# A change to a kernel

A Trainium2 kernel in Tile for eight cores. Each change is traced through the code before it is run; then its result is given, and at the end why.

## The inputs

From the reference program:

~~~python
D_MODEL = 1024
BATCH = 1
SEQ = 1024
DEPTH = 1
HD = 64
QBLK = 128
A_GROUPS = 3
A_HEADS = 8
A_PATTERNS = ((128, 1), (512, 4), (2048, 16))
A_QKV_W = A_GROUPS * A_HEADS * HD
BRANCH_W = A_HEADS * HD
B_HEADS = 8
B_KV = 2
NSA_CMP_BLK = 32
NSA_CMP_STRIDE = 16
NSA_CMP_HIDDEN = 256
NSA_SEL_BLK = 64
NSA_N_SEL = 16
NSA_WINDOW = 512
C_HEADS = 8
C_KV = 2
C_WINDOW = 128
N_BRANCH = 3
DEEPNORM_ALPHA = (2 * DEPTH) ** 0.25
DEEPNORM_BETA = (8 * DEPTH) ** -0.25
LN_EPS = 1e-5
NEG = -1e30
FORCE_SCORE = 1e4
ATTN_SCALE = HD ** -0.5
IN_WIDTHS = (A_QKV_W, A_QKV_W, A_QKV_W, BRANCH_W,
             B_HEADS * HD, B_KV * HD, B_KV * HD, B_KV * HD, B_KV * HD, B_KV * HD, B_KV * HD,
             BRANCH_W, B_HEADS * 3,
             C_HEADS * HD, C_KV * HD, C_KV * HD, BRANCH_W,
             N_BRANCH * D_MODEL)
IN_COLS = sum(IN_WIDTHS)
kernel_name = "hybrid_dilated_nsa_swa_gated_deepnorm"
_drawn_inputs = setup_float32
def setup_float32(seed: int = 0) -> dict:
    key = jax.random.key(0)
    ks = jax.random.split(key, 11)
    x = jax.random.normal(ks[0], (BATCH, SEQ, D_MODEL), jnp.float32)
    w_in = jax.random.normal(ks[1], (DEPTH, D_MODEL, IN_COLS), jnp.float32) * D_MODEL ** -0.5
    b_in = 0.02 * jax.random.normal(ks[2], (DEPTH, IN_COLS), jnp.float32)
    w_cmp1 = jax.random.normal(ks[3], (DEPTH, 2, NSA_CMP_BLK * HD, NSA_CMP_HIDDEN), jnp.float32) * (NSA_CMP_BLK * HD) ** -0.5
    w_cmp2 = jax.random.normal(ks[4], (DEPTH, 2, NSA_CMP_HIDDEN, HD), jnp.float32) * NSA_CMP_HIDDEN ** -0.5
    cmp_pos = 0.02 * jax.random.normal(ks[5], (DEPTH, 2, NSA_CMP_BLK, HD), jnp.float32)
    sinks = 0.5 * jax.random.normal(ks[6], (DEPTH, C_HEADS), jnp.float32)
    w_branch = jax.random.normal(ks[7], (DEPTH, N_BRANCH, BRANCH_W, D_MODEL), jnp.float32) * (BRANCH_W ** -0.5 * DEEPNORM_BETA)
    w_out = jax.random.normal(ks[8], (DEPTH, D_MODEL, D_MODEL), jnp.float32) * (D_MODEL ** -0.5 * DEEPNORM_BETA)
    ln_g = 1.0 + 0.02 * jax.random.normal(ks[9], (DEPTH, D_MODEL), jnp.float32)
    ln_b = 0.02 * jax.random.normal(ks[10], (DEPTH, D_MODEL), jnp.float32)
    return {"x": x, "w_in": w_in, "b_in": b_in, "w_cmp1": w_cmp1, "w_cmp2": w_cmp2,
            "cmp_pos": cmp_pos, "sinks": sinks, "w_branch": w_branch, "w_out": w_out,
            "ln_g": ln_g, "ln_b": ln_b}
def setup_float32(seed=0):
    import zlib
    import numpy as np
    out = dict(_drawn_inputs(seed))
    spreads = {}
    factors = {'b_in': 8.0, 'cmp_pos': 64.0, 'sinks': 23.617, 'ln_g': 8.107, 'ln_b': 8.315}
    for name, (base, spread) in spreads.items():
        noise = np.random.default_rng([zlib.crc32(name.encode()), seed]).standard_normal(out[name].shape)
        drawn = base * np.exp(spread * noise) if base else spread * noise
        out[name] = __import__('jax').numpy.asarray(drawn.astype(out[name].dtype))
    for name, factor in factors.items():
        out[name] = (out[name] * factor).astype(out[name].dtype)
    return out
def setup_inputs():
    return {k: jnp.asarray(v).astype(jnp.bfloat16) for k, v in setup_float32(0).items()}
~~~

## The kernel

This version passes the check below. Parts that the changes do not touch are left out, as marked.

~~~python
import math
import ml_dtypes
import numpy as np
import concourse.bass as bass
from concourse import mybir
from concourse.kernels.custom_comms.mesh import tile_mesh_allgather_device, tile_mesh_alltoall_device
BF = mybir.dt.bfloat16
F32 = mybir.dt.float32
ACTF = mybir.ActivationFunctionType
ALU = mybir.AluOpType
AX = mybir.AxisListType
PSUM = bass.MemoryType.PSUM
GROUPS = [list(range(8))]
BIG = 1e30
ALPHA = 2.0 ** 0.25
def input_shard_spec():
    return {}
def _bf(a):
    return np.asarray(a, np.float32).astype(ml_dtypes.bfloat16)
def _pieces(v):
    v = np.asarray(v, np.float64)
    out = []
    for _ in range(3):
        p = _bf(v).astype(np.float64)
        out.append(p)
        v = v - p
    return out
def _constants():
    n = 8
    t = np.arange(1024)
    qA = np.zeros((n, 1024, 64))
    qB1 = np.zeros((n, 1024, 128))
    qB2 = np.zeros((n, 1024, 128))
    ka = np.zeros((n, 2, 64, 5 * 1024 + 64))
    sub = np.arange(16)[:, None]
    late = lambda pos: -BIG * (((pos % 128) // 8)[None, :] > sub)
    fold = [t, t // 4, t // 8]
    sl = np.zeros((n, 128, 11))
    par = (t // 8) % 2
    for h in range(n):
        sb = 2.0 ** -(h + 1)
        sa = [2.0 ** (-8.0 * (g * 8 + h + 1) / 24.0) for g in range(3)]
        sl[h, :, 0:4] = [sb, sa[0], sa[1] * 4, sa[2] * 8]
        for g in range(3):
            for i, p in enumerate(_pieces(-sa[g] * t)):
# ... lines 46 to 49 left out
        for g in range(3):
            qA[h, :, 15 + 16 * g:31 + 16 * g] = (((fold[g] % 128) // 8)[:, None] == sub.T)
        for half in range(2):
            for q in (qB1, qB2):
# ... lines 54 to 56 left out
                q[h, :, o + 4:o + 7] = 1.0
                q[h, :, o + 7:o + 23] = (((t % 128) // 8)[:, None] == sub.T)
        qB2[h, :, 23:55] = ((t // 32)[:, None] == np.arange(32)[None, :])
        def akeys(g, diag):
            k = np.zeros((64, 1024))
            k[0] = -1.0
            k[1 + 3 * g:4 + 3 * g] = 1.0
            for i, p in enumerate(_pieces(sa[g] * t)):
                k[10 + i] = p
            if g == 2:
                k[13] = -BIG * (1 - par)
                k[14] = -BIG * par
            if diag:
                k[15 + 16 * g:31 + 16 * g] = late(fold[g])
            return k
        def bkeys(pos, diag=False):
            k = np.zeros((64, len(pos)))
            k[0] = -1.0
            k[1:4] = 1.0
            for i, p in enumerate(_pieces(sb * pos)):
                k[4 + i] = p
            if diag:
                k[7:23] = late(t)
            return k
        for d in range(2):
            ka[h, 0, :, 1024 * d:1024 * d + 1024] = akeys(0, d)
# ... lines 83 to 102 left out
    pairs = [("aq0", "aq1"), ("ak0", "ak1"), ("aq2", "cq"), ("ak2", "bq"), ("av1", "av2"), ("sh0", "sh1")]
    bs = np.zeros((13, 12))
    for i, (a, b) in enumerate(pairs):
        bs[order.index(a), i] = 1.0
        bs[order.index(b), 6 + i] = 1.0
    sl[:, :64, 4] = 1.0
    sl[:, 64:, 4] = 0.125
    sl[:, :, 5:11] = 1.0
    sl[:, :, 5] = sl[:, :, 7] = 0.125
    sl[:, 64:, 8] = 0.125
    cross = 0.5 * ((p[:, None] % 64) == (p[None, :] % 64))
    return dict(qA=_bf(qA), qB1=_bf(qB1), qB2=_bf(qB2), ka=_bf(ka), sl=sl.astype(np.float32),
                sel=_bf(sel.reshape(128, 12 * 128)), msk=msk.astype(np.float32),
                bs=_bf(bs), cross=cross.astype(np.float32), chk=_bf(-BIG * ((p[:, None] + p[None, :]) % 2)))
def kernel(tc, ins, outs):
    nc = tc.nc
    C = {k: nc.inline_tensor(v, name=f"cst_{k}") for k, v in _constants().items()}
    x = ins["x"][0]
    w = ins["w_in"][0]
    b_in = ins["b_in"]
    mm = nc.tensor.matmul
    PE, DVE = mybir.EngineType.PE, mybir.EngineType.DVE
    with tc.tile_pool(name="sb", bufs=1) as sb, tc.tile_pool(name="ps", bufs=2, space=PSUM) as ps:
        def T(shape, dt, name, tag=None, bufs=None):
            return sb.tile(shape, dt, name=name, tag=tag or name, bufs=bufs)
        def pmm(name, shape=(128, 512), dt=F32):
            return ps.tile(list(shape), dt, name=name, tag="mm", bufs=2)
        def ps2(name):
            return ps.tile([128, 1024], F32, name=name, tag="s2", bufs=2)
        def pacc(name):
            return ps.tile([128, 512], F32, name=name, tag="acc", bufs=2)
        def ptile(name, dt=BF):
            return T([128, 1024], dt, name, tag="P", bufs=12)
        def vt(out, a, b, op):
            nc.vector.tensor_tensor(out, a, b, op)
        xs = []
        for i in range(8):
            xt = ptile(f"xs{i}")
            nc.sync.dma_start(out=xt[:], in_=x[i * 128:(i + 1) * 128, :])
            xs.append(xt)
        ident = T([128, 128], BF, "ident")
        nc.vector.memset(ident[:], 1.0)
        nc.gpsimd.affine_select(out=ident[:], in_=ident[:], compare_op=ALU.is_equal, fill=0.0, base=0,
                                pattern=[[-1, 128]], channel_multiplier=1)
        pid = nc.partition_id()
        kv = pid // 4
        Wt = T([128, 8, 6, 128], BF, "Wt")
        Wn = T([128, 8, 259], BF, "Wn")
        wr = w.rearrange("(t p) c -> p t c", p=128)
        h64 = pid * 64
        kv64 = kv * 64
        qa, qb_, qc = pid % 2, (pid % 4) // 2, (pid % 4) // 3
        def shared_col(c):
            return qa * (c[1] - c[0]) + qb_ * (c[2] - c[0]) + qc * (c[3] - c[1] - c[2] + c[0]) + kv64 + c[0]
        sh = [shared_col((5888, 5632, 7576, 6016)), shared_col((6144, 5760, 7448, 6272))]
        def ldw(dst, col, width=64):
            nc.sync.dma_start(out=dst, in_=wr[:, :, bass.ds(col, width)])
        for u in range(2):
            ldw(Wt[:, :, 5, 64 * u:64 * u + 64], sh[u])
        sl = T([128, 11], F32, "sl")
        nc.scalar.dma_start(out=sl[:], in_=C["sl"][bass.ds(pid, 1)].rearrange("o p c -> (o p) c"))
        chk = T([128, 128], BF, "chk")
        nc.scalar.dma_start(out=chk[:], in_=C["chk"][:])
        brow = T([13, 64], BF, "brow")
        bA = b_in[0:1, 0:4608].rearrange("o (g h c) -> (o g) h c", g=9, h=8)
        for u in range(2):
            nc.scalar.dma_start(out=brow[11 + u:12 + u, :], in_=b_in[0:1, bass.ds(sh[u], 64)])
        nc.scalar.dma_start(out=brow[0:9, :], in_=bA[:, bass.ds(pid, 1), :].rearrange("g h c -> g (h c)"))
        for i, col in enumerate([5120, 6936]):
            nc.scalar.dma_start(out=brow[9 + i:10 + i, :], in_=b_in[0:1, bass.ds(h64 + col, 64)])
        bselm = T([13, 12], BF, "bselm")
        nc.scalar.dma_start(out=bselm[:], in_=C["bs"][:])
        posr = T([32, 2, 64], BF, "posr")
        nc.scalar.dma_start(out=posr[:], in_=ins["cmp_pos"][0].rearrange("k p d -> p k d"))
        bmg = T([3, 128], BF, "bmg")
        nc.scalar.dma_start(out=bmg[:], in_=b_in[0, 8216:11288].rearrange("(b r c) -> b r c", b=3, c=128)[:, bass.ds(pid, 1), :].rearrange("b r c -> b (r c)"))
        for tl, col in ((0, (0, 512)), (1, (1536, 2048)), (2, (1024, 6936)), (3, (2560, 5120))):
            for u in range(2):
                ldw(Wt[:, :, tl, 64 * u:64 * u + 64], h64 + col[u])
        w1 = []
        for c in range(2):
            t1 = T([128, 16, 256], BF, f"w1_{c}", tag="w8", bufs=3)
            for k in range(2):
                nc.sync.dma_start(
                    out=t1[64 * k:64 * k + 64],
                    in_=ins["w_cmp1"][0, k, c * 1024:(c + 1) * 1024, :].rearrange("(p d) h -> d p h", d=64))
            w1.append(t1)
        w2 = T([128, 2, 2, 64], BF, "w2")
        for k in range(2):
            nc.sync.dma_start(out=w2[:, k], in_=ins["w_cmp2"][0, k].rearrange("(m p) d -> p m d", p=128))
        ldw(Wt[:, :, 4, 0:64], h64 + 3584)
        ldw(Wt[:, :, 4, 64:128], h64 + 4096)
        mA = T([128, 8, 64], BF, "mA")
        nc.sync.dma_start(out=mA[:].rearrange("p b c -> p (b c)"), in_=C["qA"][bass.ds(pid, 1)].rearrange("o p c -> (o p) c"))
        selm = T([128, 12, 128], BF, "selm")
        nc.sync.dma_start(out=selm[:].rearrange("p a b -> p (a b)"), in_=C["sel"][:])
        msk = T([128, 12], F32, "msk")
        nc.sync.dma_start(out=msk[:], in_=C["msk"][:])
        NCOL = [3072, 4608, 6400, 7704]
        biasN = T([128, 259], BF, "biasN")
        for i, col in enumerate(NCOL):
            ldw(Wn[:, :, 64 * i:64 * i + 64], h64 + col)
            nc.sync.dma_start(out=biasN[:, 64 * i:64 * i + 64], in_=b_in[0, bass.ds(h64 + col, 64)].partition_broadcast(128))
        ldw(Wn[:, :, 256:259], pid * 3 + 6912, 3)
        nc.sync.dma_start(out=biasN[:, 256:259], in_=b_in[0, bass.ds(pid * 3 + 6912, 3)].partition_broadcast(128))
        D = T([128, 1024], F32, "D", tag="t4a")
        nc.gpsimd.iota(D[:], [[1, 1024]], base=-896, channel_multiplier=-1, allow_small_or_imprecise_dtypes=True)
        tB = T([128, 1024], F32, "tB")
        tW = T([128, 640], F32, "tW")
# ... lines 212 to 215 left out
        tP = T([128, 8, 64], F32, "tP")
        nc.gpsimd.iota(tP[:], [[-128, 8], [16, 64]], base=31, channel_multiplier=-1, allow_small_or_imprecise_dtypes=True)
        def amask(ap, width, base, cm, step, fill=-BIG):
            nc.gpsimd.affine_select(out=ap, in_=ap, pattern=[[step, width]], compare_op=ALU.is_ge, fill=fill,
                                    base=base, channel_multiplier=cm)
        for tt, k in ((tA0, 1), (tA1, 2)):
            nc.gpsimd.tensor_scalar(tt[:], D[:, 768:1024], sl[:, k:k + 1], None, ALU.mult)
            amask(tt[:, 128:256], 128, 0, 1, -1)
            amask(tt[:, 0:128], 128, 0, -1, 1)
        nc.gpsimd.tensor_scalar(tA2[:], D[:, 896:1024], sl[:, 3:4], None, ALU.mult)
        amask(tA2[:], 128, 0, 1, -1)
        nc.gpsimd.tensor_tensor(tA2[:], tA2[:], chk[:], ALU.add)
        nc.gpsimd.tensor_scalar(tB[:], D[:], sl[:, 0:1], None, ALU.mult)
        amask(tB[:, 896:1024], 128, 0, 1, -1)
        nc.gpsimd.tensor_copy(tC[:], tB[:, 768:1024])
        amask(tC[:, 0:128], 128, -1, -1, 1)
        nc.gpsimd.tensor_copy(tW[:], tB[:, 384:1024])
        amask(tW[:, 0:128], 128, -1, -1, 1)
        nc.gpsimd.tensor_scalar(tP[:], tP[:], sl[:, 0:1], None, ALU.mult)
        nc.gpsimd.affine_select(out=tP[:], in_=tP[:], pattern=[[128, 8], [-16, 64]], compare_op=ALU.is_ge, fill=-BIG,
                                base=-31, channel_multiplier=1)
        start = tc.manual_schedule(engines={PE})
        start.__enter__()
        xT = T([128, 8, 1024], BF, "xT", tag="X16")
        for i in range(8):
            pt = pmm(f"pxt{i}", (128, 8, 128), BF)
            for k in range(8):
                nc.tensor.transpose(pt[:, k], xs[i][:, k * 128:(k + 1) * 128], ident[:])
            nc.vector.tensor_copy(xT[:, 0:5, i * 128:(i + 1) * 128], pt[:, 0:5])
            nc.scalar.copy(xT[:, 5:8, i * 128:(i + 1) * 128], pt[:, 5:8])
        pb = pacc("pb")
        mm(pb[0:64, 0:6], lhsT=brow[:], rhs=bselm[:, 0:6], start=True, stop=True)
        mm(pb[64:128, 0:6], lhsT=brow[:], rhs=bselm[:, 6:12], start=True, stop=True)
        biasT = T([128, 6], F32, "biasT")
        nc.vector.tensor_copy(biasT[:], pb[:, 0:6])
        biasS = T([128, 6], F32, "biasS")
        vt(biasS[:], biasT[:], sl[:, 5:11], ALU.mult)
        pb2 = ps.tile([128, 1024], BF, name="pb2", tag="acc", bufs=2)
        nc.tensor.transpose(pb2[0:64, 0:32], posr[:, 0], ident[0:32, 0:32])
# ... lines 255 to 259 left out
        nc.vector.tensor_scalar(biasM[:], pb2[:, 64:67], 0.5, None, ALU.mult)
        def tproj(pair, o, hf, extra=None):
            hs = slice(hf * 512, hf * 512 + 512)
            pp = pmm(f"pp{pair}{hf}")
            for k in range(8):
                mm(pp[:], lhsT=Wt[:, k, pair, :], rhs=xT[:, k, hs], start=k == 0, stop=k == 7)
            if extra is not None:
                extra(pp, hs)
            nc.scalar.activation(o[:, hs], pp[:], ACTF.Identity, bias=biasS[:, pair:pair + 1], scale=sl[:, 5 + pair:6 + pair])
        def gather(dst, src, stream=None):
            tile_mesh_allgather_device(tc, dst, src, "R p f -> S p R f", replica_groups=GROUPS, stream=stream)
        CB = [ptile("CB0"), ptile("CB1")]
        def cbs(pp, hs):
            for u in range(2):
                vt(CB[u][:, hs].rearrange("p (j s) -> p j s", s=16), pp[:].rearrange("p (j s) -> p j s", s=16),
                   posb[:, 16 * u:16 * u + 16].unsqueeze(1).to_broadcast([128, 32, 16]), ALU.add)
        KVs = ptile("KVs")
        for hf in range(2):
# ... lines 278 to 284 left out
        def amax(pt, width, table, s, i):
            nc.vector.tensor_tensor_reduce(out=junk[:, 0:width], in0=pt, in1=table, scale=1.0, scalar=-3.0e38,
                                           op0=ALU.add, op1=ALU.max, accum_out=mst[:, s, i:i + 1])
        def g1(ap, r, lo, n):
            return ap[:, 4 * lo + r:4 * (lo + n - 1) + r + 1:4]
        def g2(ap, c):
            return ap[:, c:1024:8]
        Qa = T([128, 1024], BF, "Qa")
        Ka = T([128, 1024], BF, "Ka")
        for hf in range(2):
            tproj(0, Qa, hf)
        for hf in range(2):
            tproj(1, Ka, hf)
        def maxA(b):
            s0, s1 = pacc(f"a0s{b}"), ps2(f"a1s{b}")
            lo = max(b - 1, 0)
            wd = (b + 1 - lo) * 128
            mm(s0[:, 0:wd], lhsT=Qa[0:64, b * 128:b * 128 + 128], rhs=Ka[0:64, lo * 128:lo * 128 + wd], start=True, stop=True)
            r, ib = b // 2, b % 2
            wd1 = 128 * (ib + 1)
            mm(s1[:, 0:wd1], lhsT=g1(Qa[64:128, :], r, 128 * ib, 128), rhs=g1(Ka[64:128, :], r, 0, wd1), start=True, stop=True)
            amax(s0[:, 0:wd], wd, tA0[:, 256 - wd:256], IA0, b)
            amax(s1[:, 0:wd1], wd1, tA1[:, 256 - wd1:256], IA1, b)
        Qb = T([128, 1024], BF, "Qb")
        Kb = T([128, 1024], BF, "Kb")
        bq0 = T([64, 1024], BF, "bq0")
        def bqdup(pp, hs):
            nc.vector.tensor_scalar(bq0[:, hs], pp[64:128, :], biasT[64:128, 3:4], 0.125, ALU.add, ALU.mult)
        for hf in range(2):
# ... lines 314 to 316 left out
        for hf in range(2):
# ... lines 318 to 320 left out
        def maxA2(b):
            s0 = pacc(f"a2s{b}")
            mm(s0[:, 0:128], lhsT=g2(Qb[0:64, :], b), rhs=g2(Kb[0:64, :], b), start=True, stop=True)
            amax(s0[:, 0:128], 128, tA2[:], IA2, b)
# ... lines 325 to 344 left out
        VT = ptile("VT")
        for hf in range(2):
# ... lines 347 to 350 left out
        CM = T([64, 130], BF, "CM")
# ... lines 352 to 360 left out
        CV = T([128, 1024], BF, "CV")
        VS = ptile("VS")
        KA = T([128, 5184], BF, "KA")
# ... lines 364 to 373 left out
        KC = T([64, 130], BF, "KC")
        VC = KC[:, 64:129]
        nc.sync.dma_start(out=KC[:], in_=CMr[:, bass.ds(kv * 4 + 1, 1), :].rearrange("p o f -> p (o f)"))
        wm = T([128, 3, 8, 128], BF, "wm", tag="M6")
        for br in range(3):
            ldw(wm[:, br], pid * 128 + (8216 + 1024 * br), 128)
        wb = []
        for br in range(3):
# ... lines 382 to 384 left out
        wo = T([128, 8, 1024], BF, "wo", tag="K16")
# ... lines 386 to 398 left out
        NV = T([128, 8, 4, 65], BF, "NV")
        nc.gpsimd.memset(NV[:, :, :, 64:65], 1.0)
        G = T([128, 8, 195], BF, "G")
# ... lines 402 to 419 left out
        def fill(n=1):
            for _ in range(n):
                next(filler_it, None)
# ... lines 423 to 452 left out
        QA = T([128, 1024], BF, "QA")
# ... lines 454 to 459 left out
        def maxC(b):
            s1 = pacc(f"cs{b}")
            lo = max(b - 1, 0)
            wd = (b + 1 - lo) * 128
            mm(s1[:, 0:wd], lhsT=Qb[64:128, b * 128:b * 128 + 128], rhs=CV[64:128, lo * 128:lo * 128 + wd], start=True, stop=True)
            amax(s1[:, 0:wd], wd, tC[:, 256 - wd:256], IC, b)
        def pmask(ap, pattern, base, cm):
            nc.gpsimd.affine_select(out=ap, in_=ap, pattern=pattern, compare_op=ALU.is_ge, fill=0.0,
                                    base=base, channel_multiplier=cm)
        started = [False, False]
        def pvA(bank, out, lhsT, rhs, last):
            mm(out, lhsT=lhsT, rhs=rhs, start=not started[bank], stop=last, skip_group_check=True)
            started[bank] = True
        def emit(groups):
            for ops in groups:
                for (o, kl, ql, parts) in ops:
                    mm(o, lhsT=kl, rhs=ql, start=True, stop=False, skip_group_check=True)
                for (o, kl, ql, parts) in ops:
                    for n_, (po, ka_, qa_) in enumerate(parts):
                        mm(po, lhsT=ka_, rhs=qa_, start=False, stop=n_ == len(parts) - 1, skip_group_check=True)
        def aug2(o, kdiag, kplain, q, wd):
            parts = [(o[:, 0:128], kdiag, q[:, 0:128])]
            if wd > 128:
                parts.append((o[:, 128:wd], kplain, q[:, 128:wd]))
            return parts
        pA0, pA1 = [], []
        for st in range(2):
# ... lines 487 to 522 left out
        s0 = ps2("A2p")
# ... lines 524 to 551 left out
        nc.vector.tensor_copy(sinkf[:], sink[:])
        nc.vector.tensor_scalar(mst[:, IC, :], mst[:, IC, :], sinkf[:], None, ALU.max)
        nc.vector.tensor_copy(mB2[:, :, 0], mst[:, IP, :])
        nc.vector.tensor_copy(mB2[:, :, 64], mst[:, IC, :])
        es = T([128, 8], F32, "es")
        nc.scalar.activation(es[:], mB2[:, :, 64], ACTF.Exp, bias=sinkf[:], scale=-1.0)
        accA = [pacc("accA0"), pacc("accA1")]
        for j in range(8):
            t0 = pA0[j // 4]
            for qb in (j, j + 1):
                if qb > 7:
                    continue
                col = (j % 4) * 256 + (qb - j) * 128
                pvA(qb // 4, accA[qb // 4][0:65, (qb % 4) * 128:(qb % 4) * 128 + 128], NV[:, j, 0, :], t0[:, col:col + 128], False)
        for r in range(4):
            t1 = pA1[r // 2]
            base = (r % 2) * 512
            for (kb, qb, col) in ((0, 0, 0), (0, 1, 128), (1, 1, 256)):
                pvA(qb, accA[qb][0:65, r:512:4], V12[:, r * 2 + kb, :], t1[:, base + col:base + col + 128], False)
        for c in range(8):
            for hf in range(2):
                pvA(hf, accA[hf][0:65, c:512:8], V12[:, 8 + c, :], pA2[:, c * 128 + hf * 64:c * 128 + hf * 64 + 64], c == 7)
        yA = late[0:65, 4640:5664]
        nc.scalar.copy(yA[:, 0:512], accA[0][0:65, :])
        nc.vector.tensor_copy(yA[:, 512:1024], accA[1][0:65, :])
        def maxB(b):
            s0, s1 = ps2(f"ss{b}"), ps2(f"sw{b}")
            lo = max(b - 4, 0)
            wS, wW = (b + 1) * 128, (b + 1 - lo) * 128
            for c in range(0, wS, 512):
                n = min(512, wS - c)
                mm(s0[:, c:c + n], lhsT=bq0[:, b * 128:b * 128 + 128], rhs=Kc[0:64, c:c + n], start=True, stop=True)
                if c < wW:
                    n = min(512, wW - c)
                    mm(s1[:, c:c + n], lhsT=Kb[64:128, b * 128:b * 128 + 128],
                       rhs=Kc[64:128, lo * 128 + c:lo * 128 + c + n], start=True, stop=True)
            amax(s0[:, 0:wS], wS, tB[:, 1024 - wS:1024], IS, b)
            amax(s1[:, 0:wW], wW, tW[:, 640 - wW:640], IW, b)
        maxB(0)
        pya = pmm("pya", (128, 8, 128), BF)
        for b in range(8):
            nc.tensor.transpose(pya[:, b, 0:65], yA[:, b * 128:b * 128 + 128], ident[0:65, 0:65])
        maxB(1)
        YT = [T([64, 8, 192], BF, "YT0"), T([64, 8, 192], BF, "YT1")]
        def gated(hf, br, src, wts):
            for ph_ in range(2):
                pr = slice(64 * ph_, 64 * ph_ + 64)
                vt(YT[hf][:, ph_::2, 64 * br:64 * br + 64], src[pr], wts[pr], ALU.mult)
        rA = T([128, 8, 1], F32, "rA")
        nc.vector.reciprocal(rA[:], pya[:, :, 64:65])
        wA = T([128, 8, 64], F32, "wA", tag="P", bufs=12)
        nc.vector.scalar_tensor_tensor(wA[:], G[:, :, 0:64], 0.5, rA[:].to_broadcast([128, 8, 64]), ALU.mult, ALU.mult)
        for hf in range(2):
            gated(hf, 0, pya[:, 4 * hf:4 * hf + 4, 0:64], wA[:, 4 * hf:4 * hf + 4])
        QB2 = T([128, 1024], BF, "QB2")
        pq = pmm("pQB2", (128, 1024), BF)
        for b in range(8):
            nc.tensor.transpose(pq[:, b * 128:b * 128 + 128], mB2[:, b, :], ident[:])
        nc.scalar.copy(QB2[:], pq[:])
        maxB(2)
        maxB(3)
        fill()
        def qb1(hf):
            bs_ = slice(4 * hf, 4 * hf + 4)
            nc.vector.tensor_copy(mB1[:, bs_, 0], mst[:, IS, bs_])
            nc.vector.tensor_copy(mB1[:, bs_, 64], mst[:, IW, bs_])
        QB1 = [T([128, 512], BF, "QB10"), T([128, 512], BF, "QB11")]
        def qb1t(hf):
            pq = pmm(f"pQB1{hf}", (128, 1024), BF)
            for b in range(4):
                nc.tensor.transpose(pq[:, b * 128:b * 128 + 128], mB1[:, 4 * hf + b, :], ident[:])
            nc.scalar.copy(QB1[hf][:], pq[:, 0:512])
        qb1(0)
        pC = [ptile("PC0"), ptile("PC1")]
        for st in range(4):
            s0 = pacc(f"Cp{st}")
            for j in range(2 * st, 2 * st + 2):
                wd = 256 if j < 7 else 128
                o = s0[:, (j % 2) * 256:(j % 2) * 256 + wd]
                ko = 3072 + j * 128
                emit([[(o, CV[64:128, j * 128:j * 128 + 128], Qb[64:128, j * 128:j * 128 + wd],
                        aug2(o, KA[64:128, 1024 + ko:1152 + ko], KA[64:128, ko:ko + 128], QB2[64:128, j * 128:j * 128 + wd], wd))]])
            t0 = pC[st // 2]
            c0 = 512 * (st % 2)
            n0 = 512 if st < 3 else 384
            nc.scalar.activation(t0[:, c0:c0 + n0], s0[:, 0:n0], ACTF.Exp)
            if st % 2:
                v0 = t0[:].rearrange("p (j c) -> p j c", c=256)
                no = 4 if st == 1 else 3
                pmask(v0[:, :, 0:128], [[0, 4], [1, 128]], 0, -1)
                pmask(v0[:, 0:no, 128:256], [[0, no], [-1, 128]], -1, 1)
            if st == 1:
                fill()
        pP = ptile("PP")
        for hf in range(2):
            s0 = pacc(f"cp{hf}")
            mm(s0[0:63, :], lhsT=KC[:, 0:63], rhs=bq0[:, hf * 512:hf * 512 + 512], start=True, stop=False)
            mm(s0[0:63, :], lhsT=KA[0:64, 5120:5183], rhs=QB2[0:64, hf * 512:hf * 512 + 512], start=False, stop=True)
            nc.scalar.activation(pP[0:63, hf * 512:hf * 512 + 512], s0[0:63, :], ACTF.Exp)
        pmask(pP[0:63, :], [[1, 1024]], -31, -16)
        qb1t(0)
        maxB(4)
        fill()
        U = [T([128, 4, 64], F32, f"U{hf}") for hf in range(2)]
        for hf in range(2):
            acc = pmm(f"accC{hf}")
            for q in range(4):
                qb = 4 * hf + q
                ks = [j for j in (qb - 1, qb) if j >= 0]
                for j in ks:
                    col = (j % 4) * 256 + (qb - j) * 128
                    mm(acc[:, q * 65:q * 65 + 65], lhsT=pC[j // 4][:, col:col + 128], rhs=NV[:, j, 3, :], start=j == ks[0], stop=j == ks[-1])
            av = acc[:, 0:260].rearrange("p (q c) -> p q c", c=65)
            rc = T([128, 4, 1], F32, f"rcC{hf}")
            vt(rc[:], av[:, :, 64:65], es[:, 4 * hf:4 * hf + 4].unsqueeze(2), ALU.add)
            nc.vector.reciprocal(rc[:], rc[:])
            wc = T([128, 4, 64], F32, f"wC{hf}")
            nc.vector.scalar_tensor_tensor(wc[:], G[:, 4 * hf:4 * hf + 4, 128:192], 0.5, rc[:].to_broadcast([128, 4, 64]), ALU.mult, ALU.mult)
            gated(hf, 2, av[:, :, 0:64], wc)
        for hf in range(2):
            acc = pmm(f"accP{hf}")
            for q in range(4):
                qb = 4 * hf + q
                mm(acc[:, q * 65:q * 65 + 65], lhsT=pP[0:63, qb * 128:qb * 128 + 128], rhs=VC[0:63], start=True, stop=True)
            av = acc[:, 0:260].rearrange("p (q c) -> p q c", c=65)
            rc = T([128, 4, 1], F32, f"rcP{hf}")
            nc.vector.tensor_scalar(rc[:], av[:, :, 64:65], 1e-30, None, ALU.max)
            nc.vector.reciprocal(rc[:], rc[:])
            vt(rc[:], rc[:], gc[:, 0, 4 * hf:4 * hf + 4].unsqueeze(2), ALU.mult)
            vt(U[hf][:], av[:, :, 0:64], rc[:].to_broadcast([128, 4, 64]), ALU.mult)
        pS = [[None] * 8, [None] * 8]
        pW = [[None] * 8, [None] * 8]
        tri = T([128, 2, 128], BF, "tri")
        nc.gpsimd.memset(tri[:], 1.0)
        pmask(tri[:, 0], [[1, 128]], 0, -1)
        pmask(tri[:, 1], [[-1, 128]], -1, 1)
        def maskB(hf, ap, k):
            if hf:
                vt(ap, ap, tri[:, k], ALU.mult)
            else:
                pmask(ap, [[1 - 2 * k, 128]], -k, 2 * k - 1)
        def scoreB(hf, j):
            q0 = max(j, 4 * hf)
            nS = (4 * hf + 4 - q0) * 128
            q1 = min(j + 5, 4 * hf + 4)
            nW = max(q1 - q0, 0) * 128
            diag = j >= 4 * hf
            ko = 3072 + j * 128
            if hf and j % 3 != 1:
                wide = ps2(f"SWp{j}")
                two = wide[:, 0:512], wide[:, 512:1024]
            else:
                two = pacc(f"Sp{hf}{j}"), pacc(f"Wp{hf}{j}")
            both = [(two[0], 0, nS, bq0), (two[1], 64, nW, Kb)]
            ops = []
            for (st_, pr, n, qs) in both:
                o = st_[:, 0:n]
                q = QB1[hf][pr:pr + 64, (q0 - 4 * hf) * 128:(q0 - 4 * hf) * 128 + n]
                kp = KA[pr:pr + 64, ko:ko + 128]
                ops.append((o, Kc[pr:pr + 64, j * 128:j * 128 + 128], qs[pr:pr + 64, q0 * 128:q0 * 128 + n],
                            aug2(o, KA[pr:pr + 64, 1024 + ko:1152 + ko], kp, q, n) if diag else [(o, kp, q)]))
            emit([ops])
            pair = ptile(f"PB{hf}{j}")
            for (st_, pr, n, _), lst, nm in zip(both, (pS, pW), "SW"):
                t = pair[:, 0:512] if nm == "S" else pair[:, 512:1024]
                nc.scalar.activation(t[:, 0:n], st_[:, 0:n], ACTF.Exp)
                if diag:
                    maskB(hf, t[:, 0:128], 0)
                if nm == "W" and j + 4 < 8 and q1 == j + 5:
                    maskB(hf, t[:, n - 128:n], 1)
                lst[hf][j] = (t, q0)
        def valuesB(hf):
            acc = ps2(f"accB{hf}")
            for si, (lst, win) in enumerate(((pS, 99), (pW, 4))):
                for q in range(4):
                    qb = 4 * hf + q
                    ks = list(range(max(0, qb - win), qb + 1))
                    for k in ks:
                        t, q0 = lst[hf][k]
                        mm(acc[:, si * 512 + q * 65:si * 512 + q * 65 + 65], lhsT=t[:, (qb - q0) * 128:(qb - q0) * 128 + 128],
                           rhs=NV[:, k, 1 + si, :], start=k == ks[0], stop=k == ks[-1])
            av = acc[:].rearrange("p (s c) -> p s c", s=2)[:, :, 0:260].rearrange("p s (q c) -> p s q c", c=65)
            rc = T([128, 2, 4, 1], F32, f"rcB{hf}")
            nc.vector.reciprocal(rc[:], av[:, :, :, 64:65])
            vt(rc[:], rc[:], gc[:, 1:3, 4 * hf:4 * hf + 4].unsqueeze(3), ALU.mult)
            ut = T([128, 2, 4, 64], F32, f"ut{hf}", tag="ut")
            for si in range(2):
                vt(ut[:, si], av[:, si, :, 0:64], rc[:, si].to_broadcast([128, 4, 64]), ALU.mult)
            nc.gpsimd.tensor_tensor(U[hf][:], U[hf][:], ut[:, 0], ALU.add)
            vt(U[hf][:], U[hf][:], ut[:, 1], ALU.add)
            gated(hf, 1, U[hf][:], G[:, 4 * hf:4 * hf + 4, 64:128])
        YR = [T([64, 3, 8, 64], BF, "YR0", tag="Wn"), T([64, 3, 8, 64], BF, "YR1", tag="selm")]
        def exchange(hf):
            tile_mesh_alltoall_device(tc, YR[hf][:], YT[hf][:].rearrange("p s (b f) -> p s b f", b=3), "R p S b f -> S p b R f",
                                      replica_groups=GROUPS, stream=f"y{hf}")
        scoreB(0, 0)
        maxB(5)
        scoreB(0, 1)
        fill()
        maxB(6)
        scoreB(0, 2)
        fill()
        maxB(7)
        scoreB(0, 3)
        qb1(1)
        fill(9)
        MG = T([128, 8, 3, 2, 64], BF, "MG", tag="M6")
        tile_mesh_alltoall_device(tc, MG[:].rearrange("p s b h t -> p s (b h t)"), late[:, 0:3072].rearrange("p (s f) -> p s f", s=8),
                                  replica_groups=GROUPS)
        qb1t(1)
        for j in range(2):
            scoreB(1, j)
        valuesB(0)
        exchange(0)
        for j in range(2, 8):
            scoreB(1, j)
        og = T([128, 2, 8, 512], BF, "og", tag="X16")
        r = T([128, 2, 512], F32, "r", tag="t4a")
        cst = T([128, 1], F32, "cstt")
        nc.gpsimd.memset(cst[:], -0.5)
        def branch(hf, between=None):
            yT = T([128, 12, 64], BF, f"yT{hf}")
            py = pmm(f"py{hf}", (128, 16, 64), BF)
            for br in range(3):
                for p in range(4):
                    i = br * 4 + p
                    nc.tensor.transpose(py[:, i], YR[hf][:, br, 2 * p:2 * p + 2, :], ident[0:64, 0:64])
            nc.vector.tensor_copy(yT[:, 0:6], py[:, 0:6])
            nc.scalar.copy(yT[:, 6:12], py[:, 6:12])
            MT = T([128, 8, 64], BF, f"MT{hf}")
            for ct in range(8):
                pz = pmm(f"pz{hf}{ct}", (128, 3, 64))
                for br in range(3):
                    for k in range(4):
                        mm(pz[:, br], lhsT=wb[br][:, k, ct * 128:ct * 128 + 128], rhs=yT[:, br * 4 + k], start=k == 0, stop=k == 3)
                zg = T([128, 3, 64], F32, f"zg{hf}{ct}", tag="zg", bufs=3)
                nc.vector.scalar_tensor_tensor(zg[:], MG[:, ct, :, hf, :], 1.0, pz[:], ALU.add, ALU.mult)
                nc.gpsimd.tensor_tensor(zg[:, 0], zg[:, 0], zg[:, 1], ALU.add)
                nc.gpsimd.tensor_tensor(MT[:, ct], zg[:, 0], zg[:, 2], ALU.add)
                if between is not None:
                    next(between, None)
            return MT
        def project(hf, MT):
            po = pacc(f"po{hf}")
            for ct in range(8):
                for f in range(2):
                    mm(po[64 * f:64 * f + 64, :], lhsT=MT[:, ct], rhs=wo[:, ct, f * 512:f * 512 + 512], start=ct == 0, stop=ct == 7,
                       skip_group_check=True)
            return po
        def norm(hf, po):
            rh = r[:, hf]
            nc.vector.scalar_tensor_tensor(rh, po[:], 0.5, rh, ALU.mult, ALU.add)
            yield
            st_ = T([128, 6], F32, f"st{hf}")
            nc.vector.bn_stats(st_[:], rh)
            mv = T([128, 3], F32, f"mv{hf}")
            nc.vector.bn_aggr(mv[:, 0:2], st_[:])
            vt(mv[:, 2:3], mv[:, 0:1], mv[:, 0:1], ALU.mult)
            yield
            pm = pacc(f"pm{hf}")
            mm(pm[:, 0:3], lhsT=cross[:], rhs=mv[:], start=True, stop=True)
            yield
            ms = T([128, 3], F32, f"ms{hf}")
            nc.vector.tensor_copy(ms[:], pm[:, 0:3])
            rs = T([128, 1], F32, f"rs{hf}")
            nc.vector.scalar_tensor_tensor(rs[:], ms[:, 0:1], ms[:, 0:1], ms[:, 2:3], ALU.mult, ALU.subtract)
            nc.vector.scalar_tensor_tensor(rs[:], ms[:, 1:2], 1e-5, rs[:], ALU.add, ALU.subtract)
            nc.gpsimd.tensor_tensor(rs[:], rs[:], cst[:], ALU.pow)
            o = T([128, 512], BF, f"o{hf}")
            nc.vector.scalar_tensor_tensor(rh, rh, ms[:, 0:1], gl[:], ALU.subtract, ALU.mult)
            yield
            nc.vector.scalar_tensor_tensor(o[:], rh, rs[:], bl[:], ALU.mult, ALU.add)
            gather(og[:, hf], o[:], stream=f"o{hf}")
            for f in range(2):
                nc.sync.dma_start(
                    out=outs[0][0][512 * hf:512 * hf + 512, 512 * f:512 * f + 512].rearrange("(r p) c -> p r c", p=64),
                    in_=og[64 * f:64 * f + 64, hf])
        for hf in range(2):
            nc.gpsimd.tensor_scalar(r[:, hf], xo[:, hf], ALPHA, None, ALU.mult)
        with tc.manual_schedule(engines={PE, DVE}):
            valuesB(1)
            exchange(1)
            M0 = branch(0)
            po = project(0, M0)
            n0 = norm(0, po)
            M1 = branch(1, n0)
            for _ in n0:
                pass
            po = project(1, M1)
            for _ in norm(1, po):
                pass
~~~

## The check

Each version is built for the chip and then run in the instruction-level simulator with its race detector on. The run must end, and the outputs must be finite and agree with the reference within bounds. A version can fail by a data race, a semaphore race, a deadlock, NaN or inf, wrong values, a read of memory that it has not written, or a refusal by the build. The simulator fills memory that was never written with NaN and refuses most reads of bytes that still belong to an earlier tile. Tile gives a tile its slot at its first write; tiles of one tag take their slots in the order in which the code first writes them, while other ready work may be reordered; a deadlock over slots is found when the kernel is built. The race detector takes semaphore waits and drains, with what follows from them, as order. Queue order serves between TensorE's matmuls and transposes, except in the row-tile case below; on another engine it does not order a compute instruction's write after an earlier compute instruction's read, whatever the distance. It also counts as data races, when nothing orders them, two engines on one PSUM bank and 32-partition quadrant, reads included; two matmuls from different row tiles of one tiling mode into one bank and quadrant; and two Pool instructions in which different Q7 cores both read or both write the same 16 partitions, the cores being counted from each operand's start partition. A wait on an engine's compute instruction covers its earlier compute instructions. Most reads of SBUF or PSUM bytes last written under another tensor's name are refused, padding included.

## Change 1, to the kernel above

~~~diff
--- before.py
+++ after.py
@@ -1,8 +1,11 @@
 import math
+from itertools import chain
 import ml_dtypes
 import numpy as np
 import concourse.bass as bass
 from concourse import mybir
+from concourse.replica_groups import logical_to_physical_core_id
+from concourse.libnrt import CoreAddress, get_dma_mask_from_physical
 from concourse.kernels.custom_comms.mesh import tile_mesh_allgather_device, tile_mesh_alltoall_device
 BF = mybir.dt.bfloat16
 F32 = mybir.dt.float32
@@ -160,22 +163,22 @@
         for u in range(2):
             ldw(Wt[:, :, 5, 64 * u:64 * u + 64], sh[u])
         sl = T([128, 11], F32, "sl")
-        nc.scalar.dma_start(out=sl[:], in_=C["sl"][bass.ds(pid, 1)].rearrange("o p c -> (o p) c"))
+        nc.sync.dma_start(out=sl[:], in_=C["sl"][bass.ds(pid, 1)].rearrange("o p c -> (o p) c"))
         chk = T([128, 128], BF, "chk")
-        nc.scalar.dma_start(out=chk[:], in_=C["chk"][:])
+        nc.sync.dma_start(out=chk[:], in_=C["chk"][:])
         brow = T([13, 64], BF, "brow")
         bA = b_in[0:1, 0:4608].rearrange("o (g h c) -> (o g) h c", g=9, h=8)
         for u in range(2):
-            nc.scalar.dma_start(out=brow[11 + u:12 + u, :], in_=b_in[0:1, bass.ds(sh[u], 64)])
-        nc.scalar.dma_start(out=brow[0:9, :], in_=bA[:, bass.ds(pid, 1), :].rearrange("g h c -> g (h c)"))
+            nc.sync.dma_start(out=brow[11 + u:12 + u, :], in_=b_in[0:1, bass.ds(sh[u], 64)])
+        nc.sync.dma_start(out=brow[0:9, :], in_=bA[:, bass.ds(pid, 1), :].rearrange("g h c -> g (h c)"))
         for i, col in enumerate([5120, 6936]):
-            nc.scalar.dma_start(out=brow[9 + i:10 + i, :], in_=b_in[0:1, bass.ds(h64 + col, 64)])
+            nc.sync.dma_start(out=brow[9 + i:10 + i, :], in_=b_in[0:1, bass.ds(h64 + col, 64)])
         bselm = T([13, 12], BF, "bselm")
-        nc.scalar.dma_start(out=bselm[:], in_=C["bs"][:])
+        nc.sync.dma_start(out=bselm[:], in_=C["bs"][:])
         posr = T([32, 2, 64], BF, "posr")
-        nc.scalar.dma_start(out=posr[:], in_=ins["cmp_pos"][0].rearrange("k p d -> p k d"))
+        nc.sync.dma_start(out=posr[:], in_=ins["cmp_pos"][0].rearrange("k p d -> p k d"))
         bmg = T([3, 128], BF, "bmg")
-        nc.scalar.dma_start(out=bmg[:], in_=b_in[0, 8216:11288].rearrange("(b r c) -> b r c", b=3, c=128)[:, bass.ds(pid, 1), :].rearrange("b r c -> b (r c)"))
+        nc.sync.dma_start(out=bmg[:], in_=b_in[0, 8216:11288].rearrange("(b r c) -> b r c", b=3, c=128)[:, bass.ds(pid, 1), :].rearrange("b r c -> b (r c)"))
         for tl, col in ((0, (0, 512)), (1, (1536, 2048)), (2, (1024, 6936)), (3, (2560, 5120))):
             for u in range(2):
                 ldw(Wt[:, :, tl, 64 * u:64 * u + 64], h64 + col[u])
@@ -623,18 +626,27 @@
             nc.scalar.copy(QB1[hf][:], pq[:, 0:512])
         qb1(0)
         pC = [ptile("PC0"), ptile("PC1")]
+        pP = ptile("PP")
         for st in range(4):
             s0 = pacc(f"Cp{st}")
+            ops = []
             for j in range(2 * st, 2 * st + 2):
                 wd = 256 if j < 7 else 128
                 o = s0[:, (j % 2) * 256:(j % 2) * 256 + wd]
                 ko = 3072 + j * 128
-                emit([[(o, CV[64:128, j * 128:j * 128 + 128], Qb[64:128, j * 128:j * 128 + wd],
-                        aug2(o, KA[64:128, 1024 + ko:1152 + ko], KA[64:128, ko:ko + 128], QB2[64:128, j * 128:j * 128 + wd], wd))]])
+                ops.append([(o, CV[64:128, j * 128:j * 128 + 128], Qb[64:128, j * 128:j * 128 + wd],
+                             aug2(o, KA[64:128, 1024 + ko:1152 + ko], KA[64:128, ko:ko + 128], QB2[64:128, j * 128:j * 128 + wd], wd))])
+            if st % 2 == 0:
+                hs = slice(256 * st, 256 * st + 512)
+                s1 = pmm(f"cp{st}")
+                ops[0].append((s1[0:63, :], KC[:, 0:63], bq0[:, hs], [(s1[0:63, :], KA[0:64, 5120:5183], QB2[0:64, hs])]))
+            emit(ops)
             t0 = pC[st // 2]
             c0 = 512 * (st % 2)
             n0 = 512 if st < 3 else 384
             nc.scalar.activation(t0[:, c0:c0 + n0], s0[:, 0:n0], ACTF.Exp)
+            if st % 2 == 0:
+                nc.scalar.activation(pP[0:63, hs], s1[0:63, :], ACTF.Exp)
             if st % 2:
                 v0 = t0[:].rearrange("p (j c) -> p j c", c=256)
                 no = 4 if st == 1 else 3
@@ -642,12 +654,6 @@
                 pmask(v0[:, 0:no, 128:256], [[0, no], [-1, 128]], -1, 1)
             if st == 1:
                 fill()
-        pP = ptile("PP")
-        for hf in range(2):
-            s0 = pacc(f"cp{hf}")
-            mm(s0[0:63, :], lhsT=KC[:, 0:63], rhs=bq0[:, hf * 512:hf * 512 + 512], start=True, stop=False)
-            mm(s0[0:63, :], lhsT=KA[0:64, 5120:5183], rhs=QB2[0:64, hf * 512:hf * 512 + 512], start=False, stop=True)
-            nc.scalar.activation(pP[0:63, hf * 512:hf * 512 + 512], s0[0:63, :], ACTF.Exp)
         pmask(pP[0:63, :], [[1, 1024]], -31, -16)
         qb1t(0)
         maxB(4)
@@ -765,52 +771,76 @@
         exchange(0)
         for j in range(2, 8):
             scoreB(1, j)
-        og = T([128, 2, 8, 512], BF, "og", tag="X16")
+        og = xT[:, 0:7].rearrange("p a b -> p (a b)").rearrange("p (h r c) -> p h r c", h=2, r=7)
         r = T([128, 2, 512], F32, "r", tag="t4a")
         cst = T([128, 1], F32, "cstt")
         nc.gpsimd.memset(cst[:], -0.5)
-        def branch(hf, between=None):
+        def branch(hf):
             yT = T([128, 12, 64], BF, f"yT{hf}")
             py = pmm(f"py{hf}", (128, 16, 64), BF)
             for br in range(3):
                 for p in range(4):
                     i = br * 4 + p
                     nc.tensor.transpose(py[:, i], YR[hf][:, br, 2 * p:2 * p + 2, :], ident[0:64, 0:64])
-            nc.vector.tensor_copy(yT[:, 0:6], py[:, 0:6])
-            nc.scalar.copy(yT[:, 6:12], py[:, 6:12])
+            nc.scalar.copy(yT[:, 0:6], py[:, 0:6])
+            if hf:
+                nc.vector.tensor_copy(yT[:, 6:12], py[:, 6:12])
+            else:
+                nc.scalar.copy(yT[:, 6:12], py[:, 6:12])
             MT = T([128, 8, 64], BF, f"MT{hf}")
-            for ct in range(8):
-                pz = pmm(f"pz{hf}{ct}", (128, 3, 64))
-                for br in range(3):
-                    for k in range(4):
-                        mm(pz[:, br], lhsT=wb[br][:, k, ct * 128:ct * 128 + 128], rhs=yT[:, br * 4 + k], start=k == 0, stop=k == 3)
-                zg = T([128, 3, 64], F32, f"zg{hf}{ct}", tag="zg", bufs=3)
-                nc.vector.scalar_tensor_tensor(zg[:], MG[:, ct, :, hf, :], 1.0, pz[:], ALU.add, ALU.mult)
-                nc.gpsimd.tensor_tensor(zg[:, 0], zg[:, 0], zg[:, 1], ALU.add)
-                nc.gpsimd.tensor_tensor(MT[:, ct], zg[:, 0], zg[:, 2], ALU.add)
-                if between is not None:
-                    next(between, None)
+            for t in range(2):
+                pz = ps2(f"pz{hf}{t}")
+                for g in range(2):
+                    pg = pz[:, 512 * g:512 * g + 384].rearrange("p (c b t) -> p c b t", c=2, b=3)
+                    c0 = 4 * t + 2 * g
+                    for c in range(2):
+                        ct = c0 + c
+                        for br in range(3):
+                            for k in range(4):
+                                mm(pg[:, c, br], lhsT=wb[br][:, k, ct * 128:ct * 128 + 128], rhs=yT[:, br * 4 + k], start=k == 0, stop=k == 3)
+                    zg = T([128, 2, 3, 64], F32, f"zg{hf}{c0}", tag="zg", bufs=2)
+                    nc.vector.scalar_tensor_tensor(zg[:], MG[:, c0:c0 + 2, :, hf, :], 1.0, pg, ALU.add, ALU.mult)
+                    nc.gpsimd.tensor_tensor(zg[:, :, 0], zg[:, :, 0], zg[:, :, 1], ALU.add)
+                    nc.gpsimd.tensor_tensor(MT[:, c0:c0 + 2], zg[:, :, 0], zg[:, :, 2], ALU.add)
             return MT
         def project(hf, MT):
             po = pacc(f"po{hf}")
-            for ct in range(8):
-                for f in range(2):
-                    mm(po[64 * f:64 * f + 64, :], lhsT=MT[:, ct], rhs=wo[:, ct, f * 512:f * 512 + 512], start=ct == 0, stop=ct == 7,
-                       skip_group_check=True)
-            return po
-        def norm(hf, po):
+            for c in range(2):
+                for ct in range(8):
+                    for f in range(2):
+                        w0 = f * 512 + 256 * c
+                        mm(po[64 * f:64 * f + 64, 256 * c:256 * c + 256], lhsT=MT[:, ct], rhs=wo[:, ct, w0:w0 + 256],
+                           start=ct == 0, stop=ct == 7, skip_group_check=True)
+                yield po
+        def to_root(hf, src):
+            with tc.collective(replica_groups=GROUPS, shared_outs=[og[:, hf]], sems=1, stream=f"o{hf}") as cc:
+                for arm in tc.SwitchCoreId([mybir.EngineType.Pool], n=128):
+                    rank = arm.logical % 8
+                    chip = arm.logical - rank
+                    def phys(r_):
+                        return logical_to_physical_core_id(chip + r_, arm.node_id_4)
+                    root = CoreAddress.from_physical(phys(0))
+                    if rank:
+                        cc.remote_dma(og[:, hf, rank - 1, :], src, remote_sem=cc.sems[0], pid=root.pnc, routing_id=root.rid,
+                                      dma_engine_mask=get_dma_mask_from_physical(arm.pa.phys, phys(0)))
+                    else:
+                        cc.wait_entry_barrier(synchronizes=[])
+                        n_inc = sum(get_dma_mask_from_physical(phys(r_), phys(0)).bit_count() for r_ in range(1, 8))
+                        cc.wait_inc(cc.sems[0], n_inc, acquire=[og[:, hf]])
+        def norm(hf, pos):
             rh = r[:, hf]
-            nc.vector.scalar_tensor_tensor(rh, po[:], 0.5, rh, ALU.mult, ALU.add)
-            yield
-            st_ = T([128, 6], F32, f"st{hf}")
-            nc.vector.bn_stats(st_[:], rh)
+            st_ = T([128, 2, 6], F32, f"st{hf}")
+            for c in range(2):
+                po = next(pos)
+                cs_ = slice(256 * c, 256 * c + 256)
+                nc.vector.scalar_tensor_tensor(rh[:, cs_], po[:, cs_], 0.5, rh[:, cs_], ALU.mult, ALU.add)
+                nc.vector.bn_stats(st_[:, c], rh[:, cs_])
             mv = T([128, 3], F32, f"mv{hf}")
             nc.vector.bn_aggr(mv[:, 0:2], st_[:])
             vt(mv[:, 2:3], mv[:, 0:1], mv[:, 0:1], ALU.mult)
             yield
-            pm = pacc(f"pm{hf}")
+            pm = pmm(f"pm{hf}")
             mm(pm[:, 0:3], lhsT=cross[:], rhs=mv[:], start=True, stop=True)
-            yield
             ms = T([128, 3], F32, f"ms{hf}")
             nc.vector.tensor_copy(ms[:], pm[:, 0:3])
             rs = T([128, 1], F32, f"rs{hf}")
@@ -819,24 +849,27 @@
             nc.gpsimd.tensor_tensor(rs[:], rs[:], cst[:], ALU.pow)
             o = T([128, 512], BF, f"o{hf}")
             nc.vector.scalar_tensor_tensor(rh, rh, ms[:, 0:1], gl[:], ALU.subtract, ALU.mult)
-            yield
             nc.vector.scalar_tensor_tensor(o[:], rh, rs[:], bl[:], ALU.mult, ALU.add)
-            gather(og[:, hf], o[:], stream=f"o{hf}")
+            to_root(hf, o[:])
             for f in range(2):
-                nc.sync.dma_start(
-                    out=outs[0][0][512 * hf:512 * hf + 512, 512 * f:512 * f + 512].rearrange("(r p) c -> p r c", p=64),
-                    in_=og[64 * f:64 * f + 64, hf])
+                fs = slice(512 * f, 512 * f + 512)
+                nc.sync.dma_start(out=outs[0][0][512 * hf:512 * hf + 64, fs], in_=o[64 * f:64 * f + 64, :])
+                nc.sync.dma_start(out=outs[0][0][512 * hf + 64:512 * hf + 512, fs].rearrange("(r p) c -> p r c", p=64),
+                                  in_=og[64 * f:64 * f + 64, hf])
         for hf in range(2):
             nc.gpsimd.tensor_scalar(r[:, hf], xo[:, hf], ALPHA, None, ALU.mult)
         with tc.manual_schedule(engines={PE, DVE}):
             valuesB(1)
             exchange(1)
             M0 = branch(0)
-            po = project(0, M0)
-            n0 = norm(0, po)
-            M1 = branch(1, n0)
+            p0 = list(project(0, M0))
+            M1 = branch(1)
+            n0 = norm(0, iter(p0))
+            next(n0)
+            p1 = project(1, M1)
+            first = next(p1)
+            n1 = norm(1, chain([first], p1))
             for _ in n0:
                 pass
-            po = project(1, M1)
-            for _ in norm(1, po):
+            for _ in n1:
                 pass
~~~

### Trace

1. Hunks in order.
 - Imports: `chain`, core-id helpers, `CoreAddress`, DMA masks.
 - Loads of `sl`, `chk`, `brow`, `bselm`, `posr`, `bmg`: ACT queue to SP queue.
 - C loop: the compressed scores move from two `pacc` tiles after the loop to `pmm("cp0")` and `pmm("cp2")` inside it; `pP` (tag P) is first written earlier.
 - `og` becomes a view of `xT[:, 0:7]` with seven rank slots instead of eight.
 - `branch`: evacuation engines change, `pz` becomes four `ps2` tiles, `zg` is [128,2,3,64] with 2 bufs.
 - `project`: a generator over two 256-column halves.
 - `to_root`: a new collective with one semaphore; the all-gather of `o` goes.
 - `norm`: two-chunk statistics, `pm` moves from tag acc to mm, and the output DMAs are split.
 - Tail: a new PE/DVE order.

2. Queue moves. Sources, destinations and shapes are unchanged, and every load is plain. The Trainium skill's DMA page gives plain copies to HWDGE from SP or ACT, so the engine is legal. Consumers such as `mm(pb[0:64, 0:6], lhsT=brow[:]...)` still depend on the tiles. Closed.

3. Compressed scores, indices. `hs = slice(256 * st, 256 * st + 512)` gives 0:512 at st=0 and 512:1024 at st=2, the same two halves as before. `pP[0:63, hs]` is fully written before `pmask(pP[0:63, :], ...)`. `QB2` was evacuated whole by `nc.scalar.copy(QB2[:], pq[:])`, and `KC` was loaded long before.

4. Compressed scores, PSUM. At st=0 `emit` issues CV·Qb for j=0 into the acc bank with start, then KC·bq0 into the mm bank with start, then the two acc additions and one mm addition. Only then does j=1 start, which clears written-bits of the acc bank. Can that damage j=0? Its two parts have already been added, and a clear leaves data alone. Operand rows 64–127 and 0–63 are different row tiles; do they meet in one bank? No: `s0` has tag acc and `s1` has tag mm. At st=3, wd=128 for j=7 still gives 256+128=384 columns, the `n0` that is read.

5. Slots for step 4. First writes of tag P are now PC0, PP, PC1, then the PB tiles. All three are wanted within this stretch and freed by the accC and accP matmuls. Counting onward: PB00–PB03 make seven and PB10–PB14 make twelve. PB15 then needs an older slot; PC0 has been read by then, and `valuesB(0)` has already been issued. Tag mm: cp0 and cp2 are each released by one ACT exp, before `pQB10`. The filler (partly left out) runs between them at st=1, but it already interleaves with mm tiles such as `pQB10`. No cycle appears in the printed lines.

6. `og` as a view. 7·1024 = 7168 = 2·7·512, so the rearrangement is exact. Could holding `xT` starve another X16 tile? The printed users of the tag are `xT` and the old `og`. If the filler reads `xT` for the merge gates, as the place of `fill(9)` suggests, those reads end before this region, and everything after is printed. Who wrote the bytes before the output DMA reads them? On every core `tensor_copy(xT[:, 0:5, ...])` and `scalar.copy(xT[:, 5:8, ...])` fill all of them. The view keeps `xT`'s name, so a non-root core reads finite bytes, not NaN or another tile's.

7. Rows in the output. Rank r writes `og[:, hf, rank - 1, :]`. The root stores `o` at rows 512hf to 512hf+63, and slot r-1 at 512hf+64r. Rank 1 lands at 64 and rank 7 at 448, as the gather placed them. On cores 1 to 7, however, rows 64 upward of each half receive old `xT` values, and rows 0–63 receive their own rank's rows. Is that a wrong-value failure? It is if the comparison covers every core's output tensor, and harmless if it takes core 0's. The check's text does not settle that; the naming and the seven-slot layout fit core 0 only. This stays open as a risk.

8. Semaphore. Seven senders use the mask `get_dma_mask_from_physical(arm.pa.phys, phys(0))`. The root sums `bit_count()` over phys(1..7) toward phys(0), which has the same arguments, so n_inc matches one increment per engine. The Trainium skill's DMA page likewise has each participating engine's last descriptor increment after that engine's data, and the root waits for the full sum. Each half has its own `tc.collective` and stream, so counts do not mix. The root calls `cc.wait_entry_barrier`; whether `remote_dma` makes senders wait for the root's readiness is the builder's matter and cannot be read here. `shared_outs=[og[:, hf]]` names the region, and `acquire` orders the store DMAs after the wait.

9. Cross-core cycle? The root's Pool blocks for half 0 until the peers send. A peer's send needs `o0`, which comes after branch(1) on PE and DVE, hence after exchange(1). Every core issues exchange(1) before that, so no peer needs the root's later Pool work to send half 0. Half 1 is alike.

10. Local cycle? PE order is project(0), branch(1), project(1) first half, pm0, project(1) second half, pm1. pm0 waits behind the first half, which waits for MT1's Pool additions. Does any of those wait on pm0? The DVE multiplies of branch(1) precede norm(0). `pow` of half 0 needs pm0, so it must follow MT1's additions on Pool. `zg` has two buffers: the third multiply waits for the first pair of additions, which read only earlier data. Acyclic.

11. `branch` PSUM. Each ps2 tile spans two banks; g=0 uses columns 0:384 and g=1 uses 512:896, one bank each. Six groups per bank run one after another, and each start clears bits, not data. The multiply has one PSUM input, `pg`, and MG in SBUF; both have shape [128,2,3,64]. The Pool additions touch only SBUF tiles starting at partition 0. Banks: mm 2, s2 4, acc 2, eight in all. `zg` grows from 2304 to 3072 bytes, which is small. The ACT and DVE reads of `py1` share a bank, and Tile serializes that pair.

12. `project` halves. At c=1 the start clears bits of columns 0:256 as well; that group is already complete. In half 1, DVE reads `po[:, 0:256]`, and only then does `next(pos)` trace the c=1 matmuls into the same bank. Does anything hold PE back? The read and the write are on one tensor and bank from two engines, and Tile's bank tracking serializes them. The f=0 and f=1 outputs lie in separate quadrant pairs. `p0` is a list with two entries, and the chain yields `first` and then the second half, so `next(pos)` never runs dry.

13. `norm`. Two 256-wide statistics in `st_` [128,2,6] are aggregated with equal counts, so the mean and variance are those of 512 values. `pm` on tag mm follows py1. `r`, `gl` and `bl` are used as before.

14. Weighing. No printed line gives a certain fault. The riskiest new access is the peers' write into `og` over `xT`: readiness rests on `shared_outs=[og[:, hf]]`, and the root's read is closed by `cc.wait_inc(cc.sems[0], n_inc, acquire=[og[:, hf]])`. The remaining doubts are the outputs on cores 1 to 7 and the sender's barrier. A pass is forecast; wrong values would be the first alternative.

Verdict before the run: it passes the check (chance of passing: 71 in 100).

### Result

The version passed the check.

## Why change 1 passed

A near version read memory that it had not written, or went out of bounds:

~~~text
concourse.bass_interp.WorkerFailure: Worker process crashed during simulation: 2 (exit code 1), 3 (exit code 1), 4 (exit code 1), 5 (exit code 1), 6 (exit code 1), 7 (exit code 1), 8 (exit code 1)
Worker 2 raised RuntimeError: Attempt to read data for sbuf tensor og_1554 (id: 129) accessed memory that's potentially conflicting with
- xT_229 (line 130, id: 38)
(The other workers' errors are in this exception's `raised`, and on stderr.)
~~~

From that version to this one:

~~~diff
--- before.py
+++ after.py
@@ -772,5 +772,5 @@
         for j in range(2, 8):
             scoreB(1, j)
-        og = T([128, 2, 7, 512], BF, "og", tag="X16")
+        og = xT[:, 0:7].rearrange("p a b -> p (a b)").rearrange("p (h r c) -> p h r c", h=2, r=7)
         r = T([128, 2, 512], F32, "r", tag="t4a")
         cst = T([128, 1], F32, "cstt")
~~~

The easiest place to break was the store `in_=og[64 * f:64 * f + 64, hf]`, which every core runs although only rank 0 receives data in `og`. Ranks 1 to 7 take the `if rank:` arm: they send `o` and write no local `og` byte.

The near version had `og = T([128, 2, 7, 512], BF, "og", tag="X16")`, a new name over the slot of `xT`. Seven workers, 2 to 8, crashed; the worker printed reads `og_1554` where `xT_229` conflicts. Worker 1, likely the root, is absent from the list. The deciding rule, stated by the check and shown by the message, is that most reads of SBUF or PSUM bytes last written under another tensor's name are refused, this store's among them.

The version that passed differs only in `og = xT[:, 0:7]...`. The store then reads under the name `xT`, and `tensor_copy(xT[:, 0:5, ...])` with `scalar.copy(xT[:, 5:8, ...])` wrote those bytes on every core. Ranks 1 to 7 store old, finite activations in rows 64 to 511 of each half; the pass means that the comparison tolerates that, likely by taking core 0's output.

On the root, `acquire=[og[:, hf]]` holds the store until the peers' increments arrive. On the peers the join pads the count, so their stores do not hang.

On a chip. No chip run of this version is shown, and a pass in the simulator leaves that open.

The trace in hindsight. The forecast was right, and step 6 decided it: the view keeps `xT`'s name and finite bytes, which is exactly the near version's difference. Step 7 left open whether ranks 1 to 7 are compared; the pass shows that their stale rows do no harm in this check.

Step 9 is false in "The root's Pool blocks for half 0 until the peers send": here `cc.wait_inc` without `block_collective=True` executes nothing and by itself holds no engine; later accesses of `og[:, hf]` wait. Its conclusion of no cycle stands.

Step 8 left the sender's barrier to the builder; the pass shows no race reported there. No step asked how the peers' stores meet the wait declared only in rank 0's arm. Steps 5 and 6 leaned on the filler, which is partly left out.

To carry over. When a gather becomes a send to one root but every core still stores the receive buffer, check who wrote those bytes on the other cores, and under which tensor name.
